# A change to a kernel

A Trainium2 kernel in Tile. Each change is traced through the code before it is run; then its result is given, and at the end why.

## The inputs

From the reference program:

~~~python
D_MODEL = 2048
BATCH = 1
SEQ = 512
DEPTH = 2
CONV_CH = 1024
CONV_GROUPS = 8
CONV_K = 31
MLA_HEADS = 8
QK_NOPE = 128
QK_ROPE = 64
V_HEAD = 128
Q_RANK = 512
KV_RANK = 512
ROPE_BASE = 10000.0
Q_BLOCK = 128
MLA_WIDTH = MLA_HEADS * V_HEAD
HGRN_HEADS = 16
HGRN_EXPAND = 128
HGRN_FDIM = HGRN_HEADS * HGRN_EXPAND
HGRN_HEAD_V = D_MODEL // HGRN_HEADS
HGRN_CHUNK = 64
EPS = 1e-6
N_EVEN = (DEPTH + 1) // 2
N_ODD = DEPTH // 2
EVEN_MIX = CONV_CH + MLA_WIDTH
EVEN_IN = 3 * CONV_CH + Q_RANK + KV_RANK + QK_ROPE + MLA_WIDTH
ODD_IN = 2 * HGRN_FDIM + 2 * D_MODEL
kernel_name = "hybrid_conv_mla_hgrn2_gated"
_drawn_inputs = setup_inputs
def setup_inputs(seed: int = 0) -> dict:
    key = jax.random.key(seed)
    ks = jax.random.split(key, 18)
    def nrm(k, shape, scale):
        return jax.random.normal(k, shape, jnp.float32) * scale
    def gain(k, shape):
        return 1.0 + 0.02 * jax.random.normal(k, shape, jnp.float32)
    return {
        "x": nrm(ks[0], (BATCH, SEQ, D_MODEL), 1.0),
        "ev_norm_g": gain(ks[1], (N_EVEN, D_MODEL)),
        "ev_w_in": nrm(ks[2], (N_EVEN, D_MODEL, EVEN_IN), D_MODEL ** -0.5),
        "conv_w": nrm(ks[3], (N_EVEN, CONV_K, CONV_CH), CONV_K ** -0.5),
        "conv_b": nrm(ks[4], (N_EVEN, CONV_CH), 0.02),
        "conv_ln_g": gain(ks[5], (N_EVEN, CONV_CH)),
        "conv_ln_b": nrm(ks[6], (N_EVEN, CONV_CH), 0.02),
        "mla_q_norm_g": gain(ks[7], (N_EVEN, Q_RANK)),
        "mla_w_uq": nrm(ks[8], (N_EVEN, Q_RANK, MLA_HEADS, QK_NOPE + QK_ROPE), Q_RANK ** -0.5),
        "mla_kv_norm_g": gain(ks[9], (N_EVEN, KV_RANK)),
        "mla_w_ukv": nrm(ks[10], (N_EVEN, KV_RANK, MLA_HEADS, QK_NOPE + V_HEAD), KV_RANK ** -0.5),
        "ev_w_out": nrm(ks[11], (N_EVEN, EVEN_MIX, D_MODEL), EVEN_MIX ** -0.5),
        "od_norm_g": gain(ks[12], (N_ODD, D_MODEL)),
        "od_w_in": nrm(ks[13], (N_ODD, D_MODEL, ODD_IN), D_MODEL ** -0.5),
        "hgrn_lb_logits": nrm(ks[14], (DEPTH, HGRN_FDIM), 0.5),
        "hgrn_norm_g": gain(ks[15], (N_ODD, HGRN_HEAD_V)),
        "od_w_out": nrm(ks[16], (N_ODD, D_MODEL, D_MODEL), D_MODEL ** -0.5),
        "final_norm_g": gain(ks[17], (D_MODEL,)),
    }
def setup_inputs(seed=0):
    import zlib
    import numpy as np
    out = dict(_drawn_inputs(seed))
    spreads = {}
    factors = {'ev_norm_g': 4.98,
     'conv_b': 12.136,
     'conv_ln_g': 27.148,
     'conv_ln_b': 27.199,
     'mla_q_norm_g': 8.0,
     'mla_kv_norm_g': 8.0,
     'od_norm_g': 8.511,
     'hgrn_norm_g': 37.979,
     'final_norm_g': 7.983}
    for name, (base, spread) in spreads.items():
        noise = np.random.default_rng([zlib.crc32(name.encode()), seed]).standard_normal(out[name].shape)
        drawn = base * np.exp(spread * noise) if base else spread * noise
        out[name] = __import__('jax').numpy.asarray(drawn.astype(out[name].dtype))
    for name, factor in factors.items():
        out[name] = (out[name] * factor).astype(out[name].dtype)
    return out
~~~

## The kernel

This version passes the check below. Parts that the changes do not touch are left out, as marked.

~~~python
from contextlib import ExitStack
import concourse.bass as bass
import concourse.tile as tile
from concourse import mybir
from concourse._compat import with_exitstack
F32 = mybir.dt.float32
F32R = mybir.dt.float32r
BF16 = mybir.dt.bfloat16
U8 = mybir.dt.uint8
AF = mybir.ActivationFunctionType
ALU = mybir.AluOpType
AX = mybir.AxisListType
P = 128
S = 512
D = 2048
NK = 16
EPS = 1e-6
CONV_K = 31
QSCALE = 192 ** -0.5
NEG = -1e30
WARM = 11
AHEAD = 2
RATE = 0.67
RATE0 = 0.4
MAN = "PE"
N_WTILES = 224
N_EARLY = 128
LAST = 2 * N_WTILES - NK
SETS = [("oi", 0), ("oi", 1), ("og", 0), ("og", 1)]
V_EVG, V_ODG, V_FING = 0, 16, 32
V_CW = 48
V_CB = V_CW + 8 * CONV_K
V_LNG = V_CB + 8
V_LNB = V_LNG + 8
V_QG = V_LNB + 8
V_KVG = V_QG + 4
V_L0 = V_KVG + 4
V_L1 = V_L0 + 16
V_HG = V_L1 + 16
NV = V_HG + 1
STORES = [0, 4, 8, 12, 14, 16]
@with_exitstack
def trunk(ctx: ExitStack, tc: tile.TileContext, x, w, ws, vec, cst, rope, msk, out, order):
    nc = tc.nc
    dve, act, pool, pe = nc.vector, nc.scalar, nc.gpsimd, nc.tensor
    ctx.enter_context(tc.manual_schedule(engines={getattr(mybir.EngineType, e) for e in MAN.split()}))
    cp = ctx.enter_context(tc.tile_pool(name="cp", bufs=1))
    hp = ctx.enter_context(tc.tile_pool(name="hp", bufs=1))
    wsp = ctx.enter_context(tc.tile_pool(name="wsp", bufs=1))
    sm = ctx.enter_context(tc.tile_pool(name="sm", bufs=4))
    tp = ctx.enter_context(tc.tile_pool(name="tp", bufs=2))
    ectx = ctx.enter_context(ExitStack())
    tpc = [ectx.enter_context(tc.tile_pool(name="tpc", bufs=2)), "c"]
    psm = ctx.enter_context(tc.tile_pool(name="psm", bufs=5, space=bass.MemoryType.PSUM))
    psx = ctx.enter_context(tc.tile_pool(name="psx", bufs=3, space=bass.MemoryType.PSUM))
    def ps_mm():
        return psm.tile([P, S], F32, name="mm", tag="mm")
    def ps_x():
        return psx.tile([P, S], F32, name="aux", tag="aux")
    def tmp(name="t", bufs=None):
        if name == "c":
            return tpc[0].tile([P, S], F32, name=name, tag=tpc[1])
        return tp.tile([P, S], F32, name=name, tag=name, bufs=bufs)
    chains = []
    def spawn(gen):
        chains.append(gen)
        return gen
    hooks = []
    def tick():
        for f in hooks:
            f()
        for g in list(chains):
            if next(g, chains) is chains:
                chains.remove(g)
    def finish(*gens):
        while any(g in chains for g in gens):
            for g in [g for g in chains if g in gens]:
                if next(g, chains) is chains:
                    chains.remove(g)
    nhalf = cp.tile([P, 4], F32, name="nhalf")
    pool.memset(nhalf, -0.5)
    warm = cp.tile([P, 4], F32, name="warm")
    act.activation(warm, nhalf, AF.Tanh)
    wz = cp.tile([P, S], BF16, name="wz", tag="rb")
    dve.memset(wz, 0.0)
    wps = ps_x()
    for _ in range(WARM):
        pe.matmul(wps, wz[:, 0:P], wz, start=True, stop=True)
    vs = cp.tile([P, NV], F32, name="vs")
    nc.scalar.dma_start(vs, vec)
    raws = []
    count = [0, 0]
    def slot(n, dt, name):
        return wsp.tile([P, 2 * S], dt, name=name, tag=f"s{n}")
    def prefetch(parts=1):
        raw = slot(count[1] % 3, F32, "raw")
        n = 2 * S // parts
        for i in range(parts):
            nc.sync.dma_start(raw[:, i * n:(i + 1) * n], w[count[1]][:, i * n:(i + 1) * n])
            if i + 1 < parts:
                yield
        count[1] += 1
        raws.append(raw)
    ready = []
    def prepare():
        n = len(ready)
        if n % 2 == 0 and count[1] == n // 2:
            for _ in prefetch():
                pass
        src = raws[n // 2][:, (n % 2) * S:(n % 2 + 1) * S]
        t = slot(3 + n % 4, F32R, "wq")
        t = (t[:, :S], t[:, S:])
        split_plain(src, *t)
        ready.append(t)
    HI, LO = [2, 0, 1, 6], [3, 4, 5]
# ... lines 116 to 119 left out
    def hi_slot(dt=F32R):
        turn[0] += 1
        return slot(HI[(turn[0] - 1) % 4], dt, "wh")
    def lo_slot():
        turn[1] += 1
        return slot(LO[(turn[1] - 1) % 3], F32R, "wl")
    class Loaded:
        def __init__(self, src):
            self.src = src
        def first(self):
            self.hi = hi_slot()
            pool.dma_start(self.hi, self.src)
        def second(self):
            self.lo = lo_slot()
            act.activation(self.lo, self.hi.bitcast(F32), AF.Copy, scale=-1.0)
            pool.dma_start(self.lo, self.src, accum_op=ALU.add)
        def part(self, j):
            sl = slice(j * S, (j + 1) * S)
            return self.hi[:, sl], self.lo[:, sl]
    class Kept(Loaded):
        def __init__(self, src, k):
            self.src, self.k = src, k
        def first(self):
            self.raw = hi_slot(F32)
            nc.sync.dma_start(self.raw, self.src)
        def second(self):
            self.t = [htile(self.k + j) for j in range(2)]
            for j in range(2):
                split_plain(self.raw[:, j * S:(j + 1) * S], *self.t[j])
        def part(self, j):
            return self.t[j]
    def step_first(n):
        while done[0] < min(n + 1, len(items)):
            items[done[0]].first()
            done[0] += 1
    def step_second(n):
        while done[1] < min(n + 1, len(items)):
            items[done[1]].second()
            done[1] += 1
    def begin(n):
        step_second(n + 2)
        step_first(n + 3)
        return items[n]
    def next_quarter(key):
        order.append(key)
        n = count[0]
        count[0] = n + 1
        if n < 2 * N_EARLY:
            while len(ready) <= min(n + (AHEAD if n >= 16 else 0), 2 * N_EARLY - 1):
                prepare()
            return ready[n]
        if n % 2 == 0:
            begin(pos[0])
            pos[0] += 1
        return items[pos[0] - 1].part(n % 2)
    def mm3(ps, a, b, asl, bsl, first, last):
        pe.matmul(ps, a[0][:, asl], b[0][:, bsl], start=first, stop=False)
        pe.matmul(ps, a[0][:, asl], b[1][:, bsl], start=False, stop=False)
        pe.matmul(ps, a[1][:, asl], b[0][:, bsl], start=False, stop=last)
    FULL = slice(0, S)
    def blocks(j):
        return slice(j * P, (j + 1) * P)
    def quarter(ps, wq, h, q, nk, sl=FULL):
        for j in range(4):
            k = 4 * q + j
            mm3(ps, wq, h[k], blocks(j), sl, k == 0, k == nk - 1)
    def dense(name, col, h, nk=NK):
        ps = ps_mm()
        for q in range(nk // 4):
            quarter(ps, next_quarter((name, col, q)), h, q, nk)
            tick()
        return ps
    def split_scaled(src, g, hi, lo):
        act.activation(hi, src, AF.Copy, scale=g)
        dve.scalar_tensor_tensor(out=lo, in0=src, scalar=g, in1=hi.bitcast(F32), op0=ALU.mult, op1=ALU.subtract)
    def split_plain(src, hi, lo):
        act.activation(hi, src, AF.Copy)
        dve.tensor_tensor(out=lo, in0=src, in1=hi.bitcast(F32), op=ALU.subtract)
    def add_square(src, acc, k, eng):
        if k == 0:
            act.activation(acc, src, AF.Square)
        else:
            t = tmp("c")[:, :acc.shape[-1]]
            act.activation(t, src, AF.Square)
            eng.tensor_tensor(out=acc, in0=acc, in1=t, op=ALU.add)
    def rstd_chain(acc, n, r, dst, delay=0, scale=None, er=None):
# ... lines 206 to 209 left out
        ps = ps_x()
# ... lines 211 to 213 left out
        m = sm.tile([P, 4], F32, name="rm", tag="rm")
# ... lines 215 to 221 left out
        ps = ps_x()
# ... lines 223 to 231 left out
    def htile(k):
        return (hp.tile([P, S], F32R, name=f"hh{k}", tag=f"hh{k}"),
                hp.tile([P, S], F32R, name=f"hl{k}", tag=f"hl{k}"))
    def silu2(src, rb, dst):
        z = tmp("z")
        dve.tensor_tensor(out=z, in0=src, in1=rb, op=ALU.mult)
        t = tmp("th", bufs=1)
        act.activation(t, z, AF.Tanh, scale=0.5)
        dve.scalar_tensor_tensor(out=dst, in0=t, scalar=1.0, in1=z, op0=ALU.add, op1=ALU.mult)
        return dst
    acc = cp.tile([P, S], F32, name="acc", tag="acc")
    rb = cp.tile([P, S], F32, name="rb", tag="rb")
    r0 = cp.tile([P, 4], F32, name="r0", tag="r0")
    hT = []
    pcq = [ps_mm() for _ in range(4)]
    with tc.tile_pool(name="x0", bufs=1) as x0:
        xs = []
        def load_x(k, n):
            t = x0.tile([P, n * S], F32, name=f"x{k}")
            nc.sync.dma_start(t, x[:, k:k + n, :].rearrange("p a b -> p (a b)"))
            xs.extend(t[:, j * S:(j + 1) * S] for j in range(n))
        def h0(k):
            h = htile(k)
            split_scaled(xs[k], vs[:, V_EVG + k:V_EVG + k + 1], *h)
            hT.append(h)
# ... lines 257 to 267 left out
        cs = cp.tile([P, 256], F32, name="cs")
        nc.sync.dma_start(cs, cst)
        mk = cp.tile([P, 512], U8, name="mk")
# ... lines 271 to 273 left out
        ident = cs[:, 0:P]
# ... lines 275 to 292 left out
    la = cp.tile([P, 16], F32, name="la")
    dve.tensor_tensor(out=la, in0=vs[:, V_L1:V_L1 + 16], in1=vs[:, V_L0:V_L0 + 16], op=ALU.subtract)
    act.activation(la, la, AF.Tanh, scale=0.5)
    dve.tensor_scalar(la, la, -0.25, 0.25, op0=ALU.mult, op1=ALU.add)
    nla = cp.tile([P, 16], F32, name="nla")
    dve.tensor_scalar(nla, la, -1.0, None, op0=ALU.mult)
    hgn = cp.tile([P, 1], F32, name="hgn")
    dve.tensor_scalar(hgn, vs[:, V_HG:V_HG + 1], -0.5, None, op0=ALU.mult)
    mix = {}
    em = ectx.enter_context(tc.tile_pool(name="em", bufs=1, reuse_waits="tile"))
    cwh = em.tile([P, 8 * CONV_K], F32, name="cwh")
    pool.tensor_scalar(cwh, vs[:, V_CW:V_CW + 8 * CONV_K], 0.5, None, op0=ALU.mult)
    identb = em.tile([P, P], BF16, name="identb")
    act.activation(identb, ident, AF.Copy)
    maskb = em.tile([P, P], BF16, name="maskb")
# ... lines 308 to 310 left out
    dr = ctx.enter_context(tc.tile_pool(name="dr", bufs=1, space=bass.MemoryType.DRAM))
    mctx = ExitStack()
    mp = mctx.enter_context(tc.tile_pool(name="mp", bufs=1, reuse_waits="tile"))
    cr = mp.tile([P, S], F32, name="cr")
    sr = mp.tile([P, S], F32, name="sr")
    rk = mp.tile([P, S], F32, name="rk", tag="qnh")
# ... lines 317 to 319 left out
    def lowrank(name, gcol, a, ps, k):
        c = tmp("z")
        dve.tensor_tensor(out=c, in0=ps, in1=rb, op=ALU.mult)
        h = (mp.tile([P, S], F32R, name=f"{name}h{k}"), mp.tile([P, S], F32R, name=f"{name}l{k}"))
        split_scaled(c, vs[:, gcol + k:gcol + k + 1], *h)
        add_square(c, a, k, dve)
        return h
    aq = tmp("m", bufs=1)
    cq = [lowrank("cq", V_QG, aq, pcq[k], k) for k in range(4)]
    rq = cp.tile([P, 4], F32, name="rq")
    rqb = mp.tile([P, S], F32, name="rqb")
    cqc = spawn(rstd_chain(aq, 512, rq, rqb, 3, QSCALE))
    akv = mp.tile([P, S], F32, name="akv", tag="kTh")
    ckv = [lowrank("ckv", V_KVG, akv, dense("ckv", k, hT), k) for k in range(4)]
    rkv = cp.tile([P, 4], F32, name="rkv")
    rkvb = mp.tile([P, S], F32, name="rkvb")
    ckvc = spawn(rstd_chain(akv, 512, rkv, rkvb, 1))
    ps = dense("kpe", 0, hT)
# ... lines 338 to 344 left out
    kpe = mp.tile([P, S], F32R, name="kpe")
# ... lines 346 to 350 left out
    def attention(h, vr, qpe, kT, qn, gate):
        j = h % 4
        prob = [None] * 4
        def scores(i):
# ... lines 355 to 361 left out
            nm = sm.tile([P, 1], F32, name="nm", tag="nm")
            dve.tensor_reduce(nm, ps[:, :n], axis=AX.X, op=ALU.max, negate=True)
            pr = mp.tile([P, n], F32, name=f"pr{i}", tag=f"pr{i}")
            sn = sm.tile([P, 1], F32, name="sn", tag="sn")
            act.activation(pr, ps[:, :n], AF.Exp, bias=nm, accum_out=sn)
            rs = sm.tile([P, 1], F32, name="rs", tag="rs")
# ... lines 368 to 371 left out
        def transposes(jb):
            pt = ps_x()
            n = (4 - jb) * P
            for i in range(jb, 4):
                pe.transpose(pt[:, blocks(i - jb)], prob[i][:, blocks(jb)], ident)
            pts[jb] = mp.tile([P, n], F32, name=f"pt{jb}", tag=f"pt{jb}")
            act.activation(pts[jb], pt[:, :n], AF.Copy)
        def av(po, jb):
            pe.matmul(po[:, jb * P:], vr[:, jb, blocks(j)], pts[jb], start=jb == 0, stop=jb == 3)
# ... lines 381 to 408 left out
    def stage():
        staged[0] += 1
        i = staged[0] % 2
        return em.tile([P, S], F32, name=f"m{i}", tag=f"m{i}")
    def spill(r, t):
        mix[r] = dr.tile([P, S], F32, name=f"mix{r}")
        nc.sync.dma_start(mix[r], t)
    def conv(c, u):
        while tapping[0] != c:
            yield
        y = cbuf[c > 3 and c % 2 == 0].tile([P, S], F32, name="y", tag="y")
# ... lines 420 to 432 left out
        pt = ps_x()
        for b in range(4):
            pe.transpose(pt[:, blocks(b)], y[:, blocks(b)], ident)
        st = sm.tile([P, 4, 6], F32, name="st", tag="st")
        mv = sm.tile([P, 4, 2], F32, name="mv", tag="mv")
# ... lines 438 to 440 left out
        rs = sm.tile([P, 4], F32, name="rs4", tag="rs4")
        dve.tensor_scalar(rs, mv[:, :, 1], EPS, None, op0=ALU.add)
        pool.tensor_tensor(out=rs, in0=rs, in1=nhalf, op=ALU.pow)
        nb = sm.tile([P, 4], F32, name="nb", tag="nb")
# ... lines 445 to 454 left out
        pt = ps_x()
# ... lines 456 to 458 left out
        act.activation(yy, pt, AF.Identity, scale=vs[:, V_LNG + c:V_LNG + c + 1],
                       bias=vs[:, V_LNB + c:V_LNB + c + 1])
        t = tmp("th", bufs=1)
        act.activation(t, yy, AF.Tanh, scale=0.5)
# ... lines 463 to 466 left out
        m = stage() if c < 4 else cm[0].tile([P, S], F32, name=f"m{c}", tag=f"m{c}")
# ... lines 468 to 472 left out
    def start_conv(c, pv, pg):
        v = tmp("c")
        dve.tensor_tensor(out=v, in0=pv, in1=rb, op=ALU.mult)
        z = tmp("z")
        dve.tensor_tensor(out=z, in0=pg, in1=rb, op=ALU.mult)
        t = tmp("th", bufs=1)
        act.activation(t, z, AF.Tanh, scale=0.5)
        u = cbuf[c > 3 and c % 2 == 0].tile([P, S + CONV_K - 1], F32, name="u", tag="u")
        dve.memset(u[:, :CONV_K - 1], 0.0)
        dve.scalar_tensor_tensor(out=u[:, CONV_K - 1:], in0=t, scalar=1.0, in1=v, op0=ALU.add, op1=ALU.mult)
        return spawn(conv(c, u))
    cvs = []
    def conv_in(c):
        pv = dense("av", c, hT)
        cvs.append(start_conv(c, pv, dense("ag", c, hT)))
    def conv_gate(c):
        g = tp.tile([P, S], F32, name="gate", tag="gate", bufs=2)
        gates[c] = silu2(dense("az", c, hT), rb, g)
    def split_tile(name, src):
        t = (mp.tile([P, S], F32R, name=name + "h", tag=name + "h"), mp.tile([P, S], F32R, name=name + "l", tag=name + "l"))
        split_plain(src, *t)
        return t
    att = None
    for g in range(2):
        p1 = dense("qx1", g, cq, nk=4)
        p2 = dense("qx2", g, cq, nk=4)
        t1, t2, t3, t4 = [mp.tile([P, S], F32, name=f"t{i}", tag=f"t{i}") for i in range(4)]
# ... lines 500 to 507 left out
        vr = mp.tile([P, 4, S], F32, name="vr", tag="vr")
# ... lines 509 to 513 left out
        for j in range(4):
            h = 4 * g + j
            gate = silu2(pbz if j == 0 else dense("bz", h, hT), rb, tp.tile([P, S], F32, name="gate", tag="gate", bufs=2))
# ... lines 517 to 541 left out
    def open_xa(stack):
        xp = stack.enter_context(tc.tile_pool(name="xp", bufs=1, side="right", reuse_waits="tile"))
        xall = xp.tile([P, NK, S], F32, name="xall")
        xa[:] = [xall[:, k, :] for k in range(NK)]
        return xall
    def load_xa(src):
        for k in range(NK):
            nc.sync.dma_start(xa[k], src[:, k, :])
            yield
            yield
    open_xa(xctx)
    spawn(load_xa(x))
    xd = dr.tile([P, NK, S], F32, name="xd")
    def split_mix(pl, src):
        t = (pl.tile([P, S], F32R, name="mh", tag="mh"), pl.tile([P, S], F32R, name="ml", tag="ml"))
        split_plain(src, *t)
        return t
    def w_out(name, rows, cols, after=None):
        n = len(rows)
        if not len(cols):
            return
        ops = [mix[r] for r in rows]
        for c in cols:
            ps = ps_mm()
            for q in range(n // 4):
                quarter(ps, next_quarter((name, rows[4 * q], c)), ops, q, n)
                tick()
            dve.tensor_tensor(out=xa[c], in0=xa[c], in1=ps, op=ALU.add)
            if after is not None:
                after(c)
    H = S // 2
    acc1 = cp.tile([P, S], F32, name="acc", tag="acc")
    rb1 = cp.tile([P, S], F32, name="rb1", tag="rb")
    r1 = cp.tile([P, 4], F32, name="r1", tag="r0")
    h1 = []
    ph = []
    nring = [0]
    def ring(name):
        nring[0] += 1
        return ph[0].tile([P, 2 * S], F32, name=name, tag=f"r{nring[0] % 5}")
    tsum = {}
    class Formed(Loaded):
        def __init__(self, load, form, after=None):
            self.load, self.form, self.after = load, form, after
        def first(self):
            self.raw = self.load()
        def second(self):
            src = self.form(self.raw)
            self.hi, self.lo = hi_slot(), lo_slot()
            split_plain(src, self.hi, self.lo)
            if self.after is not None:
                self.after(self.raw)
    def t1_raw(s_, m):
        tsum[s_, m] = block(s_, 0, 0, m), block(s_, 0, 1, m)
        return tsum[s_, m]
    def t1_sum(s_, m):
        b11, b12 = tsum[s_, m]
        t = ph[0].tile([P, 2 * S], F32, name="ts", tag=f"ts{m}")
        dve.tensor_tensor(out=t, in0=b12, in1=b11, op=ALU.subtract)
        tsum[s_, m] = t
    def block(s_, r, c, m):
        t = ring("rw")
        nc.sync.dma_start(t, ws[s_, r, c, m])
        return t
    def t2(s_, m, b22):
        t = tsum[s_, m]
        dve.tensor_tensor(out=t, in0=b22, in1=t, op=ALU.subtract)
        return t
    def t4(s_, m):
        t = tsum[s_, m]
        act.activation(t, t, AF.Copy, scale=-1.0)
        pool.dma_start(t, ws[s_, 1, 0, m], accum_op=ALU.add)
    def t3(b12, b22):
        dve.tensor_tensor(out=b12, in0=b22, in1=b12, op=ALU.subtract)
        return b12
    for i in range(N_EARLY, N_EARLY + 8):
        items.append(Loaded(w[i]))
    for s_ in range(len(SETS)):
        for m in range(4):
            items.append(Formed(lambda s_=s_, m=m: t1_raw(s_, m), lambda r: r[0], lambda r, s_=s_, m=m: t1_sum(s_, m)))
# ... lines 622 to 628 left out
            def load3(s_=s_, m=m, b22=b22):
                b22[0] = block(s_, 1, 1, m)
                return b22[0]
# ... lines 632 to 635 left out
    def plain(i):
        t = ring("rw")
        nc.sync.dma_start(t, w[i])
        return t
    for i in range(N_EARLY + 8, N_WTILES):
        if i < N_EARLY + 10:
            items.append(Formed(lambda i=i: plain(i), lambda r: r))
        else:
            items.append(Loaded(w[i]) if 2 * i < LAST else Kept(w[i], 2 * i - LAST))
    def decay(h, ps, kn):
        z = tmp("z")
        dve.tensor_tensor(out=z, in0=ps, in1=rb1, op=ALU.mult)
        t = tmp("th", bufs=1)
        act.activation(t, z, AF.Tanh, scale=0.5)
        act.activation(kn, t, AF.Identity, scale=la[:, h:h + 1], bias=nla[:, h:h + 1])
        return kn
    def restore():
        for i in range(2):
            t = ring("xr")
            u = t.rearrange("p (a c) -> p a c", a=4)
            nc.sync.dma_start(u, xd[:, 4 * i:4 * i + 4, H:])
            for j in range(4):
                k = 4 * i + j
                split_scaled(u[:, j, :], vs[:, V_ODG + k:V_ODG + k + 1], h1[k][0][:, H:], h1[k][1][:, H:])
    with ectx as cctx:
        cbuf[1] = cctx.enter_context(tc.tile_pool(name="cv", bufs=1, reuse_waits="tile"))
        sp = cctx.enter_context(tc.tile_pool(name="sp", bufs=9, reuse_waits="tile"))
        cm[0] = cctx.enter_context(tc.tile_pool(name="cm", bufs=1, reuse_waits="tile"))
        rate[0] = RATE
        def split_rows(rows):
            for r in rows:
                t = mix[r]
                if r > 7 or r < 4:
                    t = stage()
                    nc.sync.dma_start(t, mix[r])
                mix[r] = split_mix(sp, t)
                yield
                yield
        b_rows = list(range(8, 16))
        cvs.append(start_conv(4, pv, dense("ag", 4, hT)))
        spl = spawn(split_rows(b_rows))
        for c in range(5, 8):
# ... lines 678 to 687 left out
        def to_h1(c):
            nc.sync.dma_start(xd[:, c, :], xa[c])
            h = htile(c)
            split_scaled(xa[c], vs[:, V_ODG + c:V_ODG + c + 1], *h)
            add_square(xa[c], acc1, c, pool)
            h1.append(h)
            if c in (10, 11, 13):
                step_first((10, 11, 13).index(c))
            if c in (12, 13, 15):
                step_second((12, 13, 15).index(c))
            if c == 15:
                step_first(3)
# ... lines 700 to 702 left out
    fp = sctx.enter_context(tc.tile_pool(name="fp", bufs=1, reuse_waits="tile"))
    xtx = ExitStack()
    xt = xtx.enter_context(tc.tile_pool(name="xt", bufs=1, reuse_waits="tile"))
    tpc[:] = [xt, "c"]
    er = cp.tile([P, 4], F32, name="er")
    c1 = spawn(rstd_chain(acc1, D, r1, rb1, 2, er=er))
    sums = [(fp.tile([P, 3 * H], F32R, name=f"fh{k}", tag=f"fh{k}"), fp.tile([P, 3 * H], F32R, name=f"fl{k}", tag=f"fl{k}"))
            for k in range(8)]
    def x_sums(k):
        u = xt.tile([P, 2, S], F32, name="xr", tag="xr", bufs=2)
        for a in range(2):
            act.activation(u[:, a, :], xa[k + 8 * a], AF.Copy, scale=vs[:, V_ODG + k + 8 * a:V_ODG + k + 8 * a + 1])
        a11, a21, a12, a22 = u[:, 0, :H], u[:, 0, H:], u[:, 1, :H], u[:, 1, H:]
        q = xt.tile([P, 3 * H], F32, name="xs", tag="xs")
        s1, s2, s4 = [q[:, i * H:(i + 1) * H] for i in range(3)]
        dve.tensor_tensor(out=s1, in0=a21, in1=a22, op=ALU.add)
        dve.tensor_tensor(out=s2, in0=s1, in1=a11, op=ALU.subtract)
        dve.tensor_tensor(out=s4, in0=a12, in1=s2, op=ALU.subtract)
        split_plain(q, *sums[k])
    def x_diff(i):
        t = ring("xr")
        u = t.rearrange("p (a c) -> p a c", a=2)
        nc.sync.dma_start(u, xd[:, 2 * i:2 * i + 2, :])
        for j in range(2):
            k = 2 * i + j
            dve.tensor_tensor(out=u[:, j, :H], in0=u[:, j, :H], in1=u[:, j, H:], op=ALU.subtract)
            split_scaled(u[:, j, :H], vs[:, V_ODG + k:V_ODG + k + 1], h1[k][0][:, H:], h1[k][1][:, H:])
    qd = [dr.tile([P, 2, S], F32, name=f"qd{h}") for h in range(2)]
    for h in range(2):
        ps = dense("oq", h, h1)
        if h == 0:
            for k in range(4):
                x_sums(k)
            finish(c1)
        z = tmp("z")
        act.activation(z, ps, AF.Copy)
        nc.sync.dma_start(qd[h][:, 0, :], z)
        ps = dense("of", h, h1)
        if h == 0:
            for k in range(4, 8):
                x_sums(k)
            xctx.close()
            xtx.close()
            ph.append(sctx.enter_context(tc.tile_pool(name="ph", bufs=1, reuse_waits="tile")))
        nc.sync.dma_start(qd[h][:, 1, :], decay(h, ps, tp.tile([P, S], F32, name="gate", tag="gate", bufs=2)))
    def operand(name, k):
        if name in ("A11", "S3"):
            return [t[:, (name == "S3") * H:][:, :H] for t in h1[k]]
        if name in ("A12", "A22"):
            return [t[:, (name == "A22") * H:][:, :H] for t in h1[k + 8]]
        i = ("S1", "S2", "S4").index(name)
        return [t[:, i * H:(i + 1) * H] for t in sums[k]]
    nbank = [0]
    def banks():
        r = []
        for _ in range(2):
            r.append(ps_mm() if nbank[0] % 8 < 5 else ps_x())
            nbank[0] += 1
        return r
    def product(ps, name, m):
        it = begin(pos[0])
        pos[0] += 1
        for j in range(2):
            k = 2 * m + j
            a = operand(name, k)
            for b in range(2):
                mm3(ps[b], a, it.part(j), blocks(b), FULL, k == 0, k == 7)
        tick()
    rh = ph[0].tile([P, 4], F32, name="rh")
    dve.tensor_scalar(rh, r1, 0.5, None, op0=ALU.mult)
    vd = [dr.tile([P, 4, S], F32, name=f"vd{g}") for g in range(4)]
    gd = [dr.tile([P, 4, S], F32, name=f"gd{g}") for g in range(4)]
    def result(s_, col, b, in0, in1):
        name, a = SETS[s_]
        o = tp.tile([P, S], F32, name="z", tag="z") if b % 2 == 0 else tp.tile([P, S], F32, name="gate", tag="gate", bufs=2)
        dve.tensor_tensor(out=o, in0=in0, in1=in1, op=ALU.add)
        if name == "oi":
            act.activation(o, o, AF.Copy, scale=r1[:, b:b + 1])
        else:
            t = tmp("th", bufs=1)
            act.activation(t, o, AF.Tanh, scale=rh[:, b:b + 1])
            dve.scalar_tensor_tensor(out=o, in0=t, scalar=1.0, in1=o, op0=ALU.add, op1=ALU.mult)
        nc.sync.dma_start((vd if name == "oi" else gd)[2 * a + col][:, b, :], o)
    def keep(tag, b):
        return ph[0].tile([P, S], F32, name=tag, tag=f"{tag}{b}")
    for s_ in range(4):
        p1, p2 = banks(), banks()
        for m in range(4):
            product(p1, "A11", m)
            product(p2, "A12", m)
            if s_ == 0 and m % 2:
                x_diff(m // 2)
        v = [keep("v", b) for b in range(2)]
        for b in range(2):
            act.activation(v[b], p1[b], AF.Copy)
        for b in range(2):
            result(s_, 0, b, p2[b], v[b])
        p5, p6 = banks(), banks()
        for m in range(4):
            product(p5, "S1", m)
            product(p6, "S2", m)
            if s_ == 0 and m % 2:
                x_diff(2 + m // 2)
        u = [keep("u", b) for b in range(2)]
        for b in range(2):
            dve.tensor_tensor(out=v[b], in0=v[b], in1=p6[b], op=ALU.add)
        for b in range(2):
            dve.tensor_tensor(out=u[b], in0=v[b], in1=p5[b], op=ALU.add)
        p3, p7 = banks(), banks()
        for m in range(4):
            product(p3, "S4", m)
            product(p7, "S3", m)
        for b in range(2):
            dve.tensor_tensor(out=v[b], in0=v[b], in1=p7[b], op=ALU.add)
        for b in range(2):
            result(s_, 1, b, p3[b], u[b])
        for b in range(2):
            result(s_, 1, 2 + b, p7[b], u[b])
        if s_ == 3:
            restore()
        p4 = banks()
        for m in range(4):
            product(p4, "A22", m)
        for b in range(2):
            result(s_, 0, 2 + b, p4[b], v[b])
    sctx.close()
    hg = ctx.enter_context(tc.tile_pool(name="hg", bufs=1, reuse_waits="tile"))
    op_ = ctx.enter_context(tc.tile_pool(name="op", bufs=7, reuse_waits="tile"))
    tpc[:] = [hg, "pi"]
    xall = open_xa(ctx)
    def hgt(name, shape=(P, S), tag=None):
        return hg.tile(list(shape), F32, name=name, tag=tag or name)
    ats = [hgt("at", (P, 4, P)), cp.tile([P, 4, P], F32, name="at2", tag="acc")]
    for at in ats:
        pool.memset(at, 0.0)
    def blk(t_, half):
        return t_.rearrange("p (n c) -> p n c", c=8)[:, :, half * 4:half * 4 + 4]
    def to_at(at, ps, groups, cols, m, b0, nb, o):
        n = P // (4 * m)
        ng = len(groups)
        w = nb * m
        src = ps[:, :ng * 192].rearrange("p (g a n c) -> p g a n c", g=ng, a=2, n=n)[:, :, cols[0], :, cols[1] * m:
                                                                                     cols[1] * m + w]
        dst = at[:, groups[0]:groups[-1] + 1, :].rearrange("p g (n c) -> p g n c", c=4 * m)[:, :, :, b0 * m:b0 * m + w]
        msk_ = mk[:, None, o:o + n * w].broadcast_to([P, ng, n * w]).rearrange("p g (n c) -> p g n c", c=w)
        dve.copy_predicated(dst, msk_, src)
    def radix4(at, X, ks, t, m, ab, o):
        n = S // (4 * m)
        def v4(a):
            return a.rearrange("p (n b c) -> p n b c", b=4, c=m)
        def bc(a, k):
            return a[:, :, :, None].broadcast_to([P, n, k, m])
        x0, x1 = v4(X[:, 0, :]), v4(X[:, 1, :])
        dve.tensor_tensor(out=x1[:, :, 1:3, :], in0=x0[:, :, 2:4, :], in1=bc(t[:, :, 1:3], 2), op=ALU.mult)
        dve.tensor_tensor(out=x1[:, :, 3, :], in0=x1[:, :, 2, :], in1=t[:, :, 1:2].broadcast_to([P, n, m]), op=ALU.mult)
        act.activation(ab[:, :, 0], t[:, :, 0], AF.Copy)
        act.activation(ab[:, :, 6], t[:, :, 3], AF.Copy)
        dve.tensor_tensor(out=ab[:, :, 1], in0=t[:, :, 0], in1=t[:, :, 1], op=ALU.mult)
        dve.tensor_tensor(out=ab[:, :, 5], in0=t[:, :, 2], in1=t[:, :, 3], op=ALU.mult)
# ... lines 862 to 865 left out
        for gg in ((0, 1), (2, 3)):
            ps = ps_x()
            for i, g in enumerate(gg):
                rhs = X[:, :, blocks(g)].rearrange("p a (n c) -> p a n c", c=4 * m)[:, :, :, m:]
                pe.matmul(ps[:, i * 192:(i + 1) * 192], ks[:, blocks(g)], rhs, start=True, stop=True)
            to_at(at, ps, gg, (0, 0), m, 1, 3, o)
            to_at(at, ps, gg, (1, 0), m, 2, 2, o + 96)
# ... lines 873 to 876 left out
    def hgrn(h, kn, q, gate, vr):
        at = ats[h % 2]
        f = hgt("f")
        dve.tensor_scalar(f, kn, -(1.0 - 2.0 ** -24), 1.0, op0=ALU.max, op1=ALU.add)
        pi, xe = hgt("pi"), hgt("xe")
        f4 = f.rearrange("p (n c) -> p n c", c=4)
        pi4 = pi.rearrange("p (n c) -> p n c", c=4)
        xe4 = xe.rearrange("p (n c) -> p n c", c=4)
        pool.memset(xe4[:, :, 3], 1.0)
        act.activation(pi4[:, :, 0], f4[:, :, 0], AF.Copy)
        act.activation(xe4[:, :, 2], f4[:, :, 3], AF.Copy)
        for i in range(1, 4):
            dve.tensor_tensor(out=pi4[:, :, i], in0=pi4[:, :, i - 1], in1=f4[:, :, i], op=ALU.mult)
        for i in (1, 0):
            dve.tensor_tensor(out=xe4[:, :, i], in0=xe4[:, :, i + 1], in1=f4[:, :, i + 1], op=ALU.mult)
        yield
        rc = hgt("rc")
        r8, f8 = [a.rearrange("p (n c) -> p n c", c=8) for a in (rc, f)]
        pool.memset(r8[:, :, 3], 1.0)
# ... lines 896 to 900 left out
        dve.tensor_tensor(out=r8[:, :, 4], in0=r8[:, :, 5], in1=f8[:, :, 5], op=ALU.mult)
        qb = hgt("qb", tag="f")
        kb = rc
        dve.tensor_tensor(out=blk(qb, 0), in0=blk(q, 0), in1=blk(rc, 0), op=ALU.mult)
        dve.tensor_tensor(out=blk(qb, 1), in0=blk(q, 1), in1=blk(pi, 1), op=ALU.mult)
        dve.tensor_tensor(out=blk(kb, 0), in0=blk(kn, 0), in1=blk(xe, 0), op=ALU.mult)
        dve.tensor_tensor(out=blk(kb, 1), in0=blk(kn, 1), in1=blk(rc, 1), op=ALU.mult)
        dve.tensor_tensor(out=blk(xe, 0), in0=blk(xe, 0), in1=blk(pi, 1)[:, :, 3:4].broadcast_to([P, 64, 4]), op=ALU.mult)
        dve.tensor_tensor(out=blk(pi, 1), in0=blk(pi, 1), in1=blk(pi, 0)[:, :, 3:4].broadcast_to([P, 64, 4]), op=ALU.mult)
        X, ks = hg.tile([P, 2, S], F32, name="X", tag="X", bufs=2), hgt("ks")
        dve.tensor_tensor(out=X[:, 0, :], in0=q, in1=pi, op=ALU.mult)
        dve.tensor_tensor(out=ks, in0=kn, in1=xe, op=ALU.mult)
        yield
        ps = ps_x()
        for g in range(4):
            pe.matmul(ps[:, blocks(g)], kb[:, blocks(g)], qb[:, blocks(g)], start=True, stop=True)
        dve.copy_predicated(at, mk[:, None, 0:P].broadcast_to([P, 4, P]), ps.rearrange("p (g c) -> p g c", g=4))
        t8 = pi.rearrange("p (n b c) -> p n b c", b=4, c=8)[:, :, :, 7]
        ab = hgt("ab", (P, 16, 8))
        yield from radix4(at, X, ks, t8, 8, ab, P)
        yield
        t32 = ab.rearrange("p (n b) c -> p n b c", b=4)[:, :, :, 3]
        ab2 = hgt("ab2", (P, 4, 8))
        yield from radix4(at, X, ks, t32, 32, ab2, P + 192)
        yield
        yield
        pt = ps_x()
        for g in range(3):
            pe.transpose(pt[:, blocks(g)], ks[:, blocks(g)], ident)
        kst = hgt("kst", tag="on")
        act.activation(kst[:, :3 * P], pt[:, :3 * P], AF.Copy)
        yield
        su = ps_x()
        for g in range(3):
            pe.matmul(su[:, blocks(g)], kst[:, blocks(g)], vr[:, g, :], start=True, stop=True)
        st = hgt("st", (P, 3 * P))
        act.activation(st[:, 0:P], su[:, 0:P], AF.Copy)
        for g in (1, 2):
            dve.scalar_tensor_tensor(out=st[:, blocks(g)], in0=st[:, blocks(g - 1)],
                                     scalar=ab2[:, g, 3:4], in1=su[:, blocks(g)], op0=ALU.mult, op1=ALU.add)
        yield
        po = ps_x()
        ss = sm.tile([P, 4], F32, name="ss", tag="ss")
        for g in range(4):
            pe.matmul(po[:, blocks(g)], at[:, g, :], vr[:, g, :], start=True, stop=g == 0)
            if g:
                pe.matmul(po[:, blocks(g)], X[:, 0, blocks(g)], st[:, blocks(g - 1)], start=False, stop=True)
        on = hgt("on")
        for g in range(4):
            act.activation(on[:, blocks(g)], po[:, blocks(g)], AF.Square, accum_out=ss[:, g:g + 1])
        rs = sm.tile([P, 4], F32, name="rs4", tag="rs4")
        dve.scalar_tensor_tensor(out=rs, in0=ss, scalar=1.0 / P, in1=er, op0=ALU.mult, op1=ALU.add)
        pool.tensor_tensor(out=rs, in0=rs, in1=nhalf, op=ALU.pow)
        pool.tensor_tensor(out=rs, in0=rs, in1=r1, op=ALU.mult)
        yield
        on = hgt("on")
        for g in range(4):
            act.activation(on[:, blocks(g)], po[:, blocks(g)], AF.Copy, scale=rs[:, g:g + 1])
        dve.tensor_tensor(out=on, in0=on, in1=gate, op=ALU.mult)
        yield
        pt = ps_x()
        for g in range(4):
            pe.transpose(pt[:, blocks(g)], on[:, blocks(g)], ident)
        mix[h] = (op_.tile([P, S], F32R, name="mh", tag="mh"), op_.tile([P, S], F32R, name="ml", tag="ml"))
        split_scaled(pt, hgn[:, 0:1], *mix[h])
    heads = []
    qk = {}
    def qk_tiles(h):
        qk[h] = (hg.tile([P, S], F32, name="q", tag="q", bufs=2), tmp("m", bufs=1) if h % 2 else hgt("kn"))
        return qk[h]
    def start(h):
        gate = tp.tile([P, S], F32, name="gate", tag="gate", bufs=2)
        nc.sync.dma_start(gate.rearrange("p (b c) -> p b c", b=4), gd[h // 4][:, :, blocks(h % 4)])
        vr = hg.tile([P, 4, P], F32, name="vr", tag="vr", bufs=2)
        nc.sync.dma_start(vr, vd[h // 4][:, :, blocks(h % 4)])
        q, kn = qk[h]
        heads.append(spawn(hgrn(h, kn, q, gate, vr)))
    for h in range(2):
        for i, t in enumerate(qk_tiles(h)):
            nc.sync.dma_start(t, qd[h][:, i, :])
    SPREAD = {0: [(6, 1, 3), (7, 0, 3), (7, 1, 3), (8, 0, 3), (8, 1, 2), (9, 0, 2)],
              1: [(9, 1, 3), (10, 0, 3), (10, 1, 3), (11, 0, 3), (11, 1, 2), (12, 0, 2)]}
    begun = [2]
    since = [99]
    def begin_chain():
        since[0] += 1
        n = len(heads)
        if n < begun[0] and since[0] >= (8 if n < 5 else 10 if n < 12 else 8):
            since[0] = 0
            start(n)
    hooks.append(begin_chain)
    def out_part(h, i):
        for g, parts in SPREAD.items():
            c = 0
            for part in parts:
                if part[:2] == (h, i):
                    if c == 0:
                        finish(*heads[:4 * g + 4])
                    w_out("ow", list(range(4 * g, 4 * g + 4)), range(c, c + part[2]))
                c += part[2]
    for h in range(2, 16):
        if h == 4:
            spawn(load_xa(xd))
        ps = dense("oq", h, h1)
        q, kn = qk_tiles(h)
        act.activation(q, ps, AF.Copy)
        out_part(h, 0)
        decay(h, dense("of", h, h1), kn)
        begun[0] = h + 1
        out_part(h, 1)
    w_out("ow", [8, 9, 10, 11], range(NK))
    assert len(heads) == 16
    finish(*heads)
    wl = [None] * NK
    ops = [mix[r] for r in range(12, 16)]
    def final(half, accs, delay):
        r2 = sm.tile([P, 4], F32, name="r2", tag="r2")
        hs = slice(half * H, half * H + H)
        row = yield from rstd_chain(accs, D, r2, None, delay)
        for c in range(NK):
            if half == 0 and c % 2 == 0:
                yield
            dve.tensor_tensor(out=xa[c][:, hs], in0=xa[c][:, hs], in1=row[:, :H], op=ALU.mult)
            if c + 1 in STORES:
                c0 = STORES[STORES.index(c + 1) - 1]
                nc.sync.dma_start(out[:, c0:c + 1, hs], xall[:, c0:c + 1, hs])
    fin = []
    for half in range(2):
        acc2 = cp.tile([P, S], F32, name="acc", tag=("acc", "rb")[half])[:, :H]
        for c in range(NK):
            if half == 0:
                wl[c] = next_quarter(("ow", 12, c))
            ps = ps_mm()[:, :H]
            sl = slice(half * H, half * H + H)
            quarter(ps, wl[c], ops, 0, 4, sl)
            dve.tensor_tensor(out=xa[c][:, sl], in0=xa[c][:, sl], in1=ps, op=ALU.add)
            if c < NK - 1:
                add_square(xa[c][:, sl], acc2, c, dve)
            else:
                last = tmp("z")[:, :H]
                add_square(xa[c][:, sl], last, 0, dve)
            act.activation(xa[c][:, sl], xa[c][:, sl], AF.Copy, scale=vs[:, V_FING + c:V_FING + c + 1])
            tick()
        fin.append(spawn(final(half, (acc2, last), 2 if half == 0 else 0)))
    finish(*fin)
def _constants():
    import numpy as np
    cst = np.zeros((P, 256), np.float32)
    cst[:, 0:P] = np.eye(P, dtype=np.float32)
    cst[:, P:] = 1.0
    inv = (np.float32(1.0) / (np.float32(10000.0) ** (np.arange(0, 64, 2, dtype=np.float32) / np.float32(64)))).astype(np.float32)
    ang = np.arange(S, dtype=np.float32)[:, None] * inv[None, :]
    c, s = np.cos(ang).astype(np.float32).T, np.sin(ang).astype(np.float32).T
    rope = np.stack([np.tile(c, (4, 1)), np.tile(s, (4, 1)), np.concatenate([c, c, -s, s], 0)], 1)
    msk = np.zeros((P, 512), np.float32)
    si, ti = np.arange(P)[:, None], np.arange(P)[None, :]
    msk[:, 0:P] = (si // 8 == ti // 8) & (si <= ti)
    o = P
    for m in (8, 32):
        for b0, nb, dist in ((1, 3, 1), (2, 2, 2), (3, 1, 3)):
            ok = (si // (4 * m) == ti // (4 * m)) & (si // m + dist == ti // m)
            cols = [t for t in range(P) if b0 <= t % (4 * m) // m < b0 + nb]
            msk[:, o:o + len(cols)] = ok[:, cols]
            o += len(cols)
    return cst, np.ascontiguousarray(rope), msk
def _per_feature(inp):
    import numpy as np
    vec = np.zeros((P, NV), np.float32)
    def put(col, v):
        v = np.asarray(v).reshape(-1, P)
        vec[:, col:col + v.shape[0]] = v.T
    put(V_EVG, inp["ev_norm_g"][0])
    put(V_ODG, inp["od_norm_g"][0])
    put(V_FING, inp["final_norm_g"])
    cw = np.asarray(inp["conv_w"])[0]
    for c in range(8):
        vec[:, V_CW + c * CONV_K:V_CW + (c + 1) * CONV_K] = cw[:, c * P:(c + 1) * P].T
# ... lines 1078 to 1086 left out
def _weights(inp, order):
    import numpy as np
    ev, eo = np.asarray(inp["ev_w_in"])[0], np.asarray(inp["ev_w_out"])[0]
    od, oo = np.asarray(inp["od_w_in"])[0], np.asarray(inp["od_w_out"])[0]
    uq, ukv = np.asarray(inp["mla_w_uq"])[0], np.asarray(inp["mla_w_ukv"])[0]
    kpe = ev[:, 4096:4160]
    kpe = np.concatenate([kpe, kpe[:, 32:], kpe[:, :32]], 1)
    cols = {"av": (ev, 0), "ag": (ev, 1024), "az": (ev, 2048), "cq": (ev, 3072), "ckv": (ev, 3584), "kpe": (kpe, 0),
            "bz": (ev, 4160), "oq": (od, 0), "of": (od, 2048), "og": (od, 6144)}
    w = np.zeros((N_WTILES, P, 2, 4, P), np.float32)
    for n, (name, a, q) in enumerate(order):
        if name in cols:
            m, c0 = cols[name]
            b = m[q * 512:(q + 1) * 512, c0 + a * P:c0 + (a + 1) * P].reshape(4, P, P)
        elif name in ("ew", "ow"):
            m = eo if name == "ew" else oo
            b = m[a * P:a * P + 512, q * P:(q + 1) * P].reshape(4, P, P)
        elif name in ("qx1", "qx2"):
            c0 = 128 if name == "qx1" else 160
            b = uq[:, 4 * a:4 * a + 4, c0:c0 + 32].reshape(4, P, P)
        elif name == "qn":
            b = uq[:, a, :128].reshape(4, P, P)
        elif name == "k":
            b = ukv[:, a, :128].reshape(4, P, P)
        else:
            b = ukv[q * P:(q + 1) * P, 4 * a:4 * a + 4, 128:].reshape(P, 4, P).transpose(1, 0, 2)
        w[n // 2, :, n % 2] = b.transpose(1, 0, 2)
    ws = np.zeros((len(SETS), 2, 2, 4, P, 2, S), np.float32)
    for n, (name, a) in enumerate(SETS):
        c0 = {"oi": 4096, "og": 6144}[name] + a * 1024
        b = od[:, c0:c0 + 1024].reshape(2, 4, 2, P, 2, S)
        ws[n] = b.transpose(0, 4, 1, 3, 2, 5)
    return w.reshape(N_WTILES, P, 2 * S), ws.reshape(len(SETS), 2, 2, 4, P, 2 * S)
def kernel(**inputs):
    import numpy as np
    import concourse.bacc as _bacc
    from concourse.bass_utils import run_bass_kernel_spmd as _run
    inp = {k: np.asarray(v) for k, v in inputs.items()}
    nc = _bacc.Bacc("TRN2", target_bir_lowering=False, num_devices=1)
    order = []
    def din(name, shape, dt=F32):
        return nc.dram_tensor(name, list(shape), dt, kind="ExternalInput").ap()
    args = [din("xT", (P, NK, S)), din("w", (N_WTILES, P, 2 * S)), din("ws", (len(SETS), 2, 2, 4, P, 2 * S)), din("vec", (P, NV)), din("cst", (P, 256)),
            din("rope", (P, 3, S)), din("msk", (P, 512))]
    out = nc.dram_tensor("out", [P, NK, S], F32, kind="ExternalOutput").ap()
    with tile.TileContext(nc) as tc:
        trunk(tc, *args, out, order)
    assert len(order) == 2 * N_WTILES
    cst, rope, msk = _constants()
    w, ws = _weights(inp, order)
    arrays = {"xT": np.ascontiguousarray(inp["x"][0].T.reshape(NK, P, S).transpose(1, 0, 2)),
              "w": w, "ws": ws, "vec": _per_feature(inp), "cst": cst, "rope": rope, "msk": msk}
    r = _run(nc, [arrays], core_ids=[0])
    o = np.asarray(r.results[0]["out"])
    return np.ascontiguousarray(o.transpose(2, 1, 0).reshape(1, S, D))
~~~

## The check

Each version is built for the chip and then run in the instruction-level simulator with its race detector on. The run must end, and the outputs must be finite and agree with the reference within bounds. A version can fail by a data race, a semaphore race, a deadlock, NaN or inf, wrong values, a read of memory that it has not written, or a refusal by the build. The simulator fills memory that was never written with NaN and refuses most reads of bytes that still belong to an earlier tile. Tile gives a tile its slot at its first write; tiles of one tag take their slots in the order in which the code first writes them, while other ready work may be reordered; a deadlock over slots is found when the kernel is built. The race detector takes semaphore waits and drains, with what follows from them, as order. Queue order serves between TensorE's matmuls and transposes, except in the row-tile case below; on another engine it does not order a compute instruction's write after an earlier compute instruction's read, whatever the distance. It also counts as data races, when nothing orders them, two engines on one PSUM bank and 32-partition quadrant, reads included; two matmuls from different row tiles of one tiling mode into one bank and quadrant; and two Pool instructions in which different Q7 cores both read or both write the same 16 partitions, the cores being counted from each operand's start partition. A wait on an engine's compute instruction covers its earlier compute instructions. Most reads of SBUF or PSUM bytes last written under another tensor's name are refused, padding included.

## Change 1, to the kernel above

~~~diff
--- before.py
+++ after.py
@@ -23,10 +23,11 @@
 RATE = 0.67
 RATE0 = 0.4
 MAN = "PE"
-N_WTILES = 224
+N_WTILES = 208
 N_EARLY = 128
 LAST = 2 * N_WTILES - NK
-SETS = [("oi", 0), ("oi", 1), ("og", 0), ("og", 1)]
+SETS = [("oi", 0), ("oi", 1), ("og", 0), ("og", 1), ("qf", 0)]
+ENTRY = (4, 5)
 V_EVG, V_ODG, V_FING = 0, 16, 32
 V_CW = 48
 V_CB = V_CW + 8 * CONV_K
@@ -727,10 +728,10 @@
             k = 2 * i + j
             dve.tensor_tensor(out=u[:, j, :H], in0=u[:, j, :H], in1=u[:, j, H:], op=ALU.subtract)
             split_scaled(u[:, j, :H], vs[:, V_ODG + k:V_ODG + k + 1], h1[k][0][:, H:], h1[k][1][:, H:])
-    qd = [dr.tile([P, 2, S], F32, name=f"qd{h}") for h in range(2)]
-    for h in range(2):
+    qd = {h: dr.tile([P, 2, S], F32, name=f"qd{h}") for h in ENTRY}
+    for h in ENTRY:
         ps = dense("oq", h, h1)
-        if h == 0:
+        if h == ENTRY[0]:
             for k in range(4):
                 x_sums(k)
             finish(c1)
@@ -738,7 +739,7 @@
         act.activation(z, ps, AF.Copy)
         nc.sync.dma_start(qd[h][:, 0, :], z)
         ps = dense("of", h, h1)
-        if h == 0:
+        if h == ENTRY[0]:
             for k in range(4, 8):
                 x_sums(k)
             xctx.close()
@@ -759,23 +760,39 @@
             r.append(ps_mm() if nbank[0] % 8 < 5 else ps_x())
             nbank[0] += 1
         return r
-    def product(ps, name, m):
+    def product(ps, name, m, feat=False):
         it = begin(pos[0])
         pos[0] += 1
         for j in range(2):
             k = 2 * m + j
             a = operand(name, k)
-            for b in range(2):
-                mm3(ps[b], a, it.part(j), blocks(b), FULL, k == 0, k == 7)
+            for b in range(4 if feat else 2):
+                if feat:
+                    mm3(ps[b // 2][:, b % 2 * H:][:, :H], it.part(j), a, blocks(b), slice(0, H), k == 0 and b % 2 == 0, k == 7)
+                else:
+                    mm3(ps[b], a, it.part(j), blocks(b), FULL, k == 0, k == 7)
         tick()
     rh = ph[0].tile([P, 4], F32, name="rh")
     dve.tensor_scalar(rh, r1, 0.5, None, op0=ALU.mult)
     vd = [dr.tile([P, 4, S], F32, name=f"vd{g}") for g in range(4)]
     gd = [dr.tile([P, 4, S], F32, name=f"gd{g}") for g in range(4)]
+    qs = [dr.tile([P, 4, 2, S], F32, name="qs0")]
     def result(s_, col, b, in0, in1):
         name, a = SETS[s_]
         o = tp.tile([P, S], F32, name="z", tag="z") if b % 2 == 0 else tp.tile([P, S], F32, name="gate", tag="gate", bufs=2)
         dve.tensor_tensor(out=o, in0=in0, in1=in1, op=ALU.add)
+        if name == "qf":
+            hs = slice(b // 2 * H, b // 2 * H + H)
+            o3 = o.rearrange("p (h c) -> p h c", h=2)
+            if col:
+                t = tmp("th", bufs=1)
+                dve.tensor_tensor(out=o3, in0=o3, in1=rb1[:, None, hs].broadcast_to([P, 2, H]), op=ALU.mult)
+                act.activation(t, o, AF.Tanh, scale=0.5)
+                for i in range(2):
+                    h = 4 * a + 2 * (b % 2) + i
+                    act.activation(o3[:, i, :], t[:, i * H:i * H + H], AF.Identity, scale=la[:, h:h + 1], bias=nla[:, h:h + 1])
+            nc.sync.dma_start(qs[a][:, 2 * (b % 2):2 * (b % 2) + 2, col, hs], o3)
+            return
         if name == "oi":
             act.activation(o, o, AF.Copy, scale=r1[:, b:b + 1])
         else:
@@ -785,11 +802,12 @@
         nc.sync.dma_start((vd if name == "oi" else gd)[2 * a + col][:, b, :], o)
     def keep(tag, b):
         return ph[0].tile([P, S], F32, name=tag, tag=f"{tag}{b}")
-    for s_ in range(4):
+    for s_ in range(len(SETS)):
+        feat = SETS[s_][0] == "qf"
         p1, p2 = banks(), banks()
         for m in range(4):
-            product(p1, "A11", m)
-            product(p2, "A12", m)
+            product(p1, "A11", m, feat)
+            product(p2, "A12", m, feat)
             if s_ == 0 and m % 2:
                 x_diff(m // 2)
         v = [keep("v", b) for b in range(2)]
@@ -799,8 +817,8 @@
             result(s_, 0, b, p2[b], v[b])
         p5, p6 = banks(), banks()
         for m in range(4):
-            product(p5, "S1", m)
-            product(p6, "S2", m)
+            product(p5, "S1", m, feat)
+            product(p6, "S2", m, feat)
             if s_ == 0 and m % 2:
                 x_diff(2 + m // 2)
         u = [keep("u", b) for b in range(2)]
@@ -810,19 +828,19 @@
             dve.tensor_tensor(out=u[b], in0=v[b], in1=p5[b], op=ALU.add)
         p3, p7 = banks(), banks()
         for m in range(4):
-            product(p3, "S4", m)
-            product(p7, "S3", m)
+            product(p3, "S4", m, feat)
+            product(p7, "S3", m, feat)
         for b in range(2):
             dve.tensor_tensor(out=v[b], in0=v[b], in1=p7[b], op=ALU.add)
         for b in range(2):
             result(s_, 1, b, p3[b], u[b])
         for b in range(2):
             result(s_, 1, 2 + b, p7[b], u[b])
-        if s_ == 3:
+        if s_ == len(SETS) - 1:
             restore()
         p4 = banks()
         for m in range(4):
-            product(p4, "A22", m)
+            product(p4, "A22", m, feat)
         for b in range(2):
             result(s_, 0, 2 + b, p4[b], v[b])
     sctx.close()
@@ -975,19 +993,23 @@
         nc.sync.dma_start(vr, vd[h // 4][:, :, blocks(h % 4)])
         q, kn = qk[h]
         heads.append(spawn(hgrn(h, kn, q, gate, vr)))
+    def load_qk(h):
+        for i, t in enumerate(qk_tiles(h)):
+            nc.sync.dma_start(t, qs[0][:, h, i, :] if h < 4 else qd[h][:, i, :])
     for h in range(2):
-        for i, t in enumerate(qk_tiles(h)):
-            nc.sync.dma_start(t, qd[h][:, i, :])
-    SPREAD = {0: [(6, 1, 3), (7, 0, 3), (7, 1, 3), (8, 0, 3), (8, 1, 2), (9, 0, 2)],
-              1: [(9, 1, 3), (10, 0, 3), (10, 1, 3), (11, 0, 3), (11, 1, 2), (12, 0, 2)]}
-    begun = [2]
+        load_qk(h)
+    SPREAD = {0: [(11, 0, 8), (11, 1, 8)],
+              1: [(12, 0, 4), (12, 1, 4), (13, 0, 8)]}
+    begun = [6]
     since = [99]
     def begin_chain():
         since[0] += 1
         n = len(heads)
-        if n < begun[0] and since[0] >= (8 if n < 5 else 10 if n < 12 else 8):
+        if n < begun[0] and since[0] >= 7:
             since[0] = 0
             start(n)
+            if n + 2 < 6:
+                load_qk(n + 2)
     hooks.append(begin_chain)
     def out_part(h, i):
         for g, parts in SPREAD.items():
@@ -998,8 +1020,8 @@
                         finish(*heads[:4 * g + 4])
                     w_out("ow", list(range(4 * g, 4 * g + 4)), range(c, c + part[2]))
                 c += part[2]
-    for h in range(2, 16):
-        if h == 4:
+    for h in range(6, 16):
+        if h == 8:
             spawn(load_xa(xd))
         ps = dense("oq", h, h1)
         q, kn = qk_tiles(h)
@@ -1113,8 +1135,8 @@
         w[n // 2, :, n % 2] = b.transpose(1, 0, 2)
     ws = np.zeros((len(SETS), 2, 2, 4, P, 2, S), np.float32)
     for n, (name, a) in enumerate(SETS):
-        c0 = {"oi": 4096, "og": 6144}[name] + a * 1024
-        b = od[:, c0:c0 + 1024].reshape(2, 4, 2, P, 2, S)
+        c0 = [S * a, 2048 + S * a] if name == "qf" else [{"oi": 4096, "og": 6144}[name] + a * 1024 + i * S for i in range(2)]
+        b = np.concatenate([od[:, c:c + S] for c in c0], 1).reshape(2, 4, 2, P, 2, S)
         ws[n] = b.transpose(0, 4, 1, 3, 2, 5)
     return w.reshape(N_WTILES, P, 2 * S), ws.reshape(len(SETS), 2, 2, 4, P, 2 * S)
 def kernel(**inputs):
~~~

### Trace

1. The diff, hunk by hunk.
 - Constants: `N_WTILES` goes from 224 to 208, `SETS` gains `("qf", 0)`, and `ENTRY = (4, 5)` is new.
 - Entry heads: `qd` becomes a dict of DRAM tiles for heads 4 and 5, and the `h == 0` tests become `ENTRY[0]`.
 - `product(..., feat)`: swaps operands and puts two 256-column groups in each PSUM bank.
 - `qs`, `result`: new DRAM tile `[P, 4, 2, S]`; the `qf` branch uses tags `z`, `gate`, `th` and reads `rb1`, `la`, `nla`.
 - Set loop: `feat` is passed on, and `restore()` moves to the last set.
 - Head start: `load_qk`, a new `SPREAD`, `begun = [6]`, spacing 7, and a load of head n+2 inside `begin_chain`. Tags `q` (2 slots), `kn` (1), `m` (1).
 - Dense loop over `range(6, 16)`; the residual load moves to h == 8.
 - `_weights`: column bases for `qf`.

2. Tile count. Heads 0 to 3 lose `oq` and `of`, eight quarters each: 32 quarters, or 16 tiles. 224 − 16 = 208. The entry heads take 16 quarters, matching the eight `Loaded(w[i])` items before the sets. The quarter count is then 272, even, so `part(n % 2)` stays aligned after the products. `LAST` = 400, so the final eight tiles are `Kept` with k = 0, 2, …, 14. The counts agree.

3. Does a second group in a bank lose its partial sum? For k = 0, b = 0 uses start=True and b = 1 uses start=False, because of `k == 0 and b % 2 == 0`. The Trainium skill's PSUM page says a starting matmul clears the bits of the whole bank in the written quadrants, and a later one overwrites where the bit is clear. The b = 1 group writes columns 256 to 511 after that clear, so it overwrites first and then accumulates. No other start falls in the bank until its next tile. The start flags lose no partial sum.

4. Shapes of the swapped product. `it.part(j)` is 512 wide, so `blocks(b)` for b = 0..3 gives four feature blocks; `a` is H = 256 wide and `slice(0, H)` covers it. The output `[:, b % 2 * H:][:, :H]` is 128 by 256. Bank b // 2 thus holds two heads. In `result`, b % 2 picks the bank, b // 2 the token half, and head 2·(b % 2) + i matches `o3[:, i, :]`. The DMA target `qs[a][:, 2 * (b % 2):…+2, col, hs]` is [P, 2, 256], like `o3`. Calls cover b = 0..3 for both columns, so all of `qs` is written before `load_qk` reads it. The weight columns concatenate q and f halves, so col 0 is q and col 1 is f. Consistent.

5. Is `rb1` written before the `qf` branch? `finish(c1)` runs in the first entry iteration; the branch runs much later and reads the same tile name. Its tag `rb` is next taken by the final `acc2`. Closed.

6. Does group 0 or 1 of `w_out` find its heads started? Each dense gives four ticks; `since` begins at 99, so starts fall at ticks 1, 8, 15, 22, 29, 36, 43. By (11, 0), 44 ticks have passed: heads 0 to 6 exist, and `finish(*heads[:4])` has all four. Head 7 starts at tick 50; (12, 0) comes at tick 68, so `heads[:8]` is full. `SPREAD` sums to 16 columns for each group. Closed.

7. Now the `kn` tag. `qk_tiles(h)` gives even heads `hgt("kn")`, from `hg` with bufs=1: one slot. Its first writes by hand:
 - before the loop, `load_qk(0)` writes kn0;
 - tick 1, head 0 starts and n + 2 = 2 < 6, so `load_qk(2)` writes kn2;
 - ticks 1 to 8 are the two denses of h = 6; after tick 8 `decay(h, dense("of", h, h1), kn)` writes kn6;
 - tick 15, head 2 starts and `load_qk(4)` writes kn4.
 The order in the one slot is kn0, kn2, kn6, kn4.

8. kn2 is written in the code before head 0's reads of kn0, since the hook runs before the chains. Is that a fault? A tile's release depends on all its accessors, so the kn2 DMA waits for head 0's DVE reads; these need nothing from kn2. That ordering closes by itself.

9. Does kn6 before kn4 close likewise? kn4 needs kn6's release, which follows every read of kn6, among them head 6's `dve.tensor_scalar(f, kn, …)` and its `ks` multiply. Head 6 starts at tick 43; head 4 at tick 29. Both write `f = hgt("f")`, one slot, in code order: f4, then `qb` of head 4 (tag `f`), f5, qb5, f6. So f6 cannot take its slot before f4 has been written and released. f4's writer reads kn4. The circle is kn4 → release of kn6 → f6 → f4 → kn4. Tiles of one tag keep the code's first-write order, so no schedule breaks it.

10. The `q` tag, 2 slots, shows the same. The first writes run q0, q1, q2 (tick 1), q6 (after tick 4), q3 (tick 8), q7 (after tick 12), q4 (tick 15). With q6 and q7 resident, q4 needs one of them read by head 6 or 7, whose `f`, `pi` and `xe` tiles come after head 4's. Tag `m` for odd heads: m1, m3 (tick 8), m7 (after tick 16), m5 (tick 22); m5 waits on head 7 in the same way. Three tags therefore agree.

11. Remaining places. Parts of `hgrn` and `radix4` are left out, but the `f` allocation, the `qb` reuse of its tag and the `kn` reads are printed. SBUF growth is nil in the touched pools, since the new tiles are in DRAM. The `restore()` move still precedes the last `A22` products, and x sums are unaffected.

12. The slot circle on `kn`, doubled on `q` and `m`, is certain on every schedule and would be met at the build, before any value is computed. The forecast is a deadlock over slots.

Verdict before the run: it deadlocks (chance of passing: 4 in 100).

### Result

The version deadlocked.

~~~text
DeadlockException: Deadlock detected!
Tile kn_10799 (needed by I-10801, InstDMACopy from kernel.py::998) is waiting for a slot of tag 'kn' (without tag= or offset=, a tile's tag is its name) of pool 'hg' (bufs=1); all of that tag's slots are held by kn_10442.
Tile q_10798 (needed by I-10800, InstDMACopy from kernel.py::998) is waiting for a slot of tag 'q' (without tag= or offset=, a tile's tag is its name) of pool 'hg' (bufs=2); all of that tag's slots are held by q_10441, q_10711.
Tile m_11050 (needed by I-11052, InstDMACopy from kernel.py::998) is waiting for a slot of tag 'm' (without tag= or offset=, a tile's tag is its name) of pool 'tp' (bufs=1); all of that tag's slots are held by m_10712.
Tile xe_11552 (needed by I-11553, InstMemset from kernel.py::903) is waiting for a slot of tag 'xe' (without tag= or offset=, a tile's tag is its name) of pool 'hg' (bufs=1); all of that tag's slots are held by xe_11309.
Tile rc_11589 (needed by I-11590, InstMemset from kernel.py::913) is waiting for a slot of tag 'rc' (without tag= or offset=, a tile's tag is its name) of pool 'hg' (bufs=1); all of that tag's slots are held by rc_11336.
Tile wh_11504 (needed by I-11505, InstDMACopy from kernel.py::132) is waiting for a slot of tag 's2' of pool 'wsp' (bufs=1); all of that tag's slots are held by wh_11220.
Tile wh_11568 (needed by I-11569, InstDMACopy from kernel.py::132) is waiting for a slot of tag 's0' of pool 'wsp' (bufs=1); all of that tag's slots are held by wh_11287.
Tile wh_11630 (needed by I-11631, InstDMACopy from kernel.py::132) is waiting for a slot of tag 's1' of pool 'wsp' (bufs=1); all of that tag's slots are held by wh_11343.
Tile th_11428 (needed by I-11429, InstActivation from kernel.py::650) is waiting for a slot of tag 'th' (without tag= or offset=, a tile's tag is its name) of pool 'tp' (bufs=1); all of that tag's slots are held by th_11129.
[cut]
~~~

## Why change 1 failed

Another version passed the same check. Against the failing version (the hunks that bear on the fault; 5 others are left out):

~~~diff
--- before.py
+++ after.py
@@ -983,9 +972,26 @@
         split_scaled(pt, hgn[:, 0:1], *mix[h])
     heads = []
     qk = {}
-    def qk_tiles(h):
-        qk[h] = (hg.tile([P, S], F32, name="q", tag="q", bufs=2), tmp("m", bufs=1) if h % 2 else hgt("kn"))
-        return qk[h]
+    def load_qk(h):
+        qk[h] = (hg.tile([P, S], F32, name="q", tag="q", bufs=2), hgt("kn"))
+        if h > 3:
+            for i, t in enumerate(qk[h]):
+                nc.sync.dma_start(t, qd[h][:, i, :])
+            return
+        rows.extend((tmp("z"), tmp("m", bufs=1)))
+        for i, t in enumerate(rows):
+            nc.sync.dma_start(t.rearrange("p (b c) -> p b c", b=4), qs[i][:, :, blocks(h)])
+    rows = []
+    def turn_qk(h):
+        for i, t in enumerate(rows):
+            pt = ps_x()
+            for b in range(4):
+                pe.transpose(pt[:, blocks(b)], t[:, blocks(b)], ident)
+            if i == 0:
+                act.activation(qk[h][0], pt, AF.Copy)
+            else:
+                act.activation(qk[h][1], pt, AF.Identity, scale=la[:, h:h + 1], bias=nla[:, h:h + 1])
+        rows.clear()
     def start(h):
         gate = tp.tile([P, S], F32, name="gate", tag="gate", bufs=2)
         nc.sync.dma_start(gate.rearrange("p (b c) -> p b c", b=4), gd[h // 4][:, :, blocks(h % 4)])
@@ -993,23 +999,20 @@
         nc.sync.dma_start(vr, vd[h // 4][:, :, blocks(h % 4)])
         q, kn = qk[h]
         heads.append(spawn(hgrn(h, kn, q, gate, vr)))
-    def load_qk(h):
-        for i, t in enumerate(qk_tiles(h)):
-            nc.sync.dma_start(t, qs[0][:, h, i, :] if h < 4 else qd[h][:, i, :])
-    for h in range(2):
-        load_qk(h)
     SPREAD = {0: [(11, 0, 8), (11, 1, 8)],
               1: [(12, 0, 4), (12, 1, 4), (13, 0, 8)]}
     begun = [6]
-    since = [99]
+    since = [2]
     def begin_chain():
         since[0] += 1
         n = len(heads)
-        if n < begun[0] and since[0] >= 7:
+        if n not in qk and n < begun[0] and since[0] >= (2 if n < 4 else 4):
+            load_qk(n)
+        if rows and since[0] >= 6:
+            turn_qk(n)
+        if n in qk and since[0] >= 7:
             since[0] = 0
             start(n)
-            if n + 2 < 6:
-                load_qk(n + 2)
     hooks.append(begin_chain)
     def out_part(h, i):
         for g, parts in SPREAD.items():
@@ -1023,11 +1026,13 @@
     for h in range(6, 16):
         if h == 8:
             spawn(load_xa(xd))
+        qd[h] = dr.tile([P, 2, S], F32, name=f"qd{h}")
         ps = dense("oq", h, h1)
-        q, kn = qk_tiles(h)
-        act.activation(q, ps, AF.Copy)
+        z = tmp("z")
+        act.activation(z, ps, AF.Copy)
+        nc.sync.dma_start(qd[h][:, 0, :], z)
         out_part(h, 0)
-        decay(h, dense("of", h, h1), kn)
+        nc.sync.dma_start(qd[h][:, 1, :], decay(h, dense("of", h, h1), tmp("m", bufs=1)))
         begun[0] = h + 1
         out_part(h, 1)
     w_out("ow", [8, 9, 10, 11], range(NK))
~~~

Tile first-writes the tiles of one tag in code order (a settled rule of the check), and `load_qk(n + 2)` inside `begin_chain` breaks head order. The dense loop fills head 6's `q` and `kn` and head 7's `q` through the same `qk_tiles` before head 4 is loaded, and head 7's `m` before head 5 is.

With four ticks per dense, `kn` is first written as kn0, kn2 (tick 1), kn6 (`decay` after tick 8), kn4 (tick 15). `kn` has one slot, so kn4 waits for kn6. kn6 is released only after head 6 reads it. Head 6's `f = hgt("f")` comes after head 4's in a one-slot tag, and head 4's `dve.tensor_scalar(f, kn, ...)` needs kn4: a circle.

The message fits: `kn_10799` waits on `kn_10442`, `q_10798` on `q_10441` and `q_10711`, `m_11050` on `m_10712`. These are likely heads 4, 6, 7 and 5; the ids do not name heads. The `xe`, `rc`, `wh` and `th` entries are likely the jam behind it.

The original kernel was protected because only heads 0 and 1 were preloaded and `range(2, 16)` took tiles in head order.

The repair cures it. Every later head's results go through `z` and `m` into `qd[h]`, and `load_qk(n)` takes `q` and `kn` only for the next head to start, so first writes follow head order.

The trace in hindsight. Step 9 decided it: the order kn0, kn2, kn6, kn4, and the circle through `f`. The recount gives the same start ticks 1, 8, 15, 22, 29, 36, 43. Step 10's `q` and `m` circles appear in the message as waits on two held `q` slots and one `m`. Step 8's doubt about kn2 is not named in the printed part, which is cut. Step 5 rests partly on the left-out `rstd_chain`, and step 9 on the printed part of `hgrn`. The findings on PSUM groups and `qs` layout are not run here, since no program was built; the passing version transposes rows read from `qs` instead, so it likely drops that `feat` path, though those hunks are not printed.

To carry over. When a preload of later heads is moved into a hook beside a loop that fills tiles of the same tags, list each tag's first writes tick by tick and check that they follow the order in which the heads consume them.
